# A change to a kernel

A Trainium2 kernel in raw Bass. Each change is traced through the code before it is run; then its result is given, and at the end why.

## The inputs

From the reference program:

~~~python
D_MODEL = 1024
BATCH = 1
SEQ = 256
DEPTH = 1
D_MIX = D_MODEL
D_ATT = D_MIX // 2
ATT_HEAD_DIM = 64
ATT_HEADS = D_ATT // ATT_HEAD_DIM
D_MLSTM = D_MIX - D_ATT
MLSTM_HEADS = 4
MLSTM_HEAD_DIM = D_MLSTM // MLSTM_HEADS
IN_WIDTH = 3 * D_ATT + 4 * D_MLSTM + 2 * MLSTM_HEADS
MOBA_BLOCK = 256
MOBA_TOPK = 3
MOBA_Q_CHUNK = 32
ROPE_THETA = 10000.0
MLSTM_CHUNK = 128
CONV_WIDTH = 4
N_GROUPS = 4
EXPERTS_PER_GROUP = 8
N_EXPERTS = N_GROUPS * EXPERTS_PER_GROUP
TOP_K_EXPERTS = 2
D_EXPERT = 512
MOE_BLOCK_ROWS = 256
NORM_EPS = 1e-6
NEG_INF = -1e30
DEPTH_2 = 2
N_MEM = 256
EPS = 1e-6
SEQ_WIDTH = 2 * D_MODEL
XA_HEADS = 4
XA_HEAD_DIM = D_MODEL // XA_HEADS
XA_WIDTH = XA_HEADS * XA_HEAD_DIM
MIX_WIDTH = SEQ_WIDTH + XA_WIDTH
GLA_HEADS = 4
GLA_DK = (D_MODEL // 2) // GLA_HEADS
GLA_DV = SEQ_WIDTH // GLA_HEADS
GLA_RANK = 16
GLA_TAU = 16.0
GLA_CHUNK = 64
S5_GROUP = 16
S5_GROUPS = SEQ_WIDTH // S5_GROUP
S5_STATE = 64
S5_CHUNK = 128
S5_DT_MIN = 1e-3
S5_DT_MAX = 1e-1
def setup_inputs(seed=0):
    out = dict(first_inputs(seed))
    for name, value in second_inputs(seed + 1).items():
        if name != "x":
            out[name + "_2"] = value
    return out
def setup_inputs(seed=0):
    import zlib
    import numpy as np
    out = dict(_drawn_inputs(seed))
    spreads = {}
    factors = {'norm1_g': 5.428,
     'conv_b': 8.0,
     'attn_out_g': 7.101,
     'mlstm_out_g': 8.0,
     'norm2_g': 3.912,
     'b_rg': 8.0,
     'b_re': 7.808,
     'norm_w_2': 3.109,
     'mem_norm_w_2': 8.0,
     'gla_gate_bias_2': 2.916,
     'gla_out_norm_w_2': 6.811,
     's5_lam_re_2': 200.0,
     's5_b_glu_2': 64.0,
     'final_norm_w_2': 22.489,
     's5_lam_im_2': 25.304,
     's5_log_step_2': 27.68,
     's5_b_re_2': 35.664,
     's5_b_im_2': 35.544,
     's5_c_re_2': 35.08,
     's5_c_im_2': 35.136}
    for name, (base, spread) in spreads.items():
        noise = np.random.default_rng([zlib.crc32(name.encode()), seed]).standard_normal(out[name].shape)
        drawn = base * np.exp(spread * noise) if base else spread * noise
        out[name] = jnp.asarray(drawn.astype(out[name].dtype))
    for name, factor in factors.items():
        out[name] = (out[name] * factor).astype(out[name].dtype)
    return out
~~~

## The kernel

This version passes the check below. Parts that the changes do not touch are left out, as marked.

~~~python
from contextlib import ExitStack
import numpy as np
import concourse.bass as bass
from concourse import mybir
F32 = mybir.dt.float32
I32 = mybir.dt.int32
U32 = mybir.dt.uint32
ALU = mybir.AluOpType
ACT = mybir.ActivationFunctionType
AX = mybir.AxisListType.X
P = 128
TOK = 256
TT = TOK // P
D = 1024
# ... lines 15 to 20 stand in the diff
TWO_PI = 2.0 * np.pi
TWO_PI_A = 6.28125
TWO_PI_B = float(np.float32(int((TWO_PI - TWO_PI_A) * 2 ** 21) / 2 ** 21))
TWO_PI_C = float(np.float32(TWO_PI - TWO_PI_A - TWO_PI_B))
ROUND = 12582912.0
N_ADA, N_IN, N_OUT, N_EXP = 12, 7, 2, 32
# ... lines 27 to 34 stand in the diff
T_S5_OUT = T_GLU + 8
# ... lines 36 to 44 stand in the diff
COLS = {}
_at = 0
for _name, _n in (("c", 8), ("b_ada", 32), ("norm1_g", 8), ("norm2_g", 8), ("conv_w", 32), ("conv_b", 8),
# ... lines 48 to 50 left out
N_COLS = _at
ROWS = {}
_at = 0
for _name, _n in (("b_g1", 1024), ("b_g2", 1024), ("attn_out_g", 512), ("mlstm_out_g", 512), ("norm_f_g", 1024),
                  ("b_router", 36), ("gla_bias", 512), ("gla_out_g", 512), ("final_norm", 1024)):
# ... lines 56 to 58 left out
class Core:
    def __init__(self, nc, ctx, dram):
        self.nc, self.ctx, self.dram = nc, ctx, dram
        self.ring = self.sb("ring", [P, RING, TILE])
        self.const = self.sb("const", [P, N_CONST])
        self.cols = self.sb("cols", [P, N_COLS])
        self.rows = self.sb("rows", [P, N_ROWS])
        self.x = self.sb("x", [P, TT, D])
        self.hT = self.sb("hT", [P, KD, TOK])
# ... lines 68 to 72 left out
        self.ps = ctx.enter_context(nc.psum_tensor("ps", [P, 8, 512], F32))
        self.stage_sems = None
        self.landed = [self.sem(f"weights_landed_{j}") for j in range(RING)]
        self.tile_done = self.sem("tile_done")
        self.stage_sems = []
    def sb(self, name, shape, dt=F32, ctx=None):
        return (ctx or self.ctx).enter_context(self.nc.sbuf_tensor(name, shape, dt))
    def sem(self, name):
        if self.stage_sems is None:
            return self.ctx.enter_context(self.nc.semaphore(name))
        self.stage_sems.append(self.nc.alloc_semaphore(name))
        return self.stage_sems[-1]
# ... lines 85 to 88 left out
    def c(self, name):
        a, b = CONSTS[name]
        return self.const[:, a:b]
# ... lines 92 to 99 left out
    def wait_tile(self, pe, n):
        pe.wait_ge(self.landed[n % RING], 16 * (n // RING + 1))
def bc(ap, axis, n):
    ap = ap.unsqueeze(axis)
    shape = list(ap.shape)
# ... lines 105 to 112 stand in the diff
    body = (n1 - n0) // RING
    if body > 1:
        with sp.Fori(0, body) as i:
            for j in range(RING):
                sp.wait_ge(k.tile_done, i * RING + (n0 + j - (RING - 1)))
                sp.dma_start(k.ring[:, (n0 + j) % RING, :],
                             k.dram["weights"][bass.ds(i * RING + (n0 + j), 1)].rearrange("a p n -> (a p) n")
                             ).then_inc(k.landed[(n0 + j) % RING], 16)
# ... lines 121 to 123 left out
def tm_tile(k, pe, n, lhs, out, k0=0):
# ... lines 125 to 127 left out
        for kk in range(KD):
            last = pe.matmul(out[:, t, :], lhs[:, k0 + kk, t * P:(t + 1) * P], w[:, kk, :],
                             start=(kk == 0), stop=(kk == KD - 1))
    last.then_inc(k.tile_done, 1)
def fm_tile(k, pe, n, rhs, out, k0=0):
# ... lines 133 to 135 left out
        for kk in range(KD):
            last = pe.matmul(out[:, f, :], w[:, kk, f * P:(f + 1) * P], rhs[:, k0 + kk, :],
                             start=(kk == 0), stop=(kk == KD - 1))
    last.then_inc(k.tile_done, 1)
# ... lines 140 to 144 left out
class NormT:
    def __init__(self, k, name, x, ctx, xn):
# ... lines 147 to 149 left out
        self.summed = k.sem(f"{name}_squares_summed")
        self.rstd_ready = k.sem(f"{name}_rstd_ready")
        self.scaled = k.sem(f"{name}_scaled")
        self.turned = k.sem(f"{name}_turned")
        self.done = k.sem(f"{name}_done")
    def act(self, act):
        for t in range(TT):
            act.activation(self.xn[:, t, :], self.x[:, t, :], ACT.Square,
                           accum_out=self.ss[:, t:t + 1]).then_inc(self.summed, 1)
    def pool(self, pool):
        pool.wait_ge(self.summed, TT)
        rsqrt_mean(self.k, pool, self.rstd[:], self.ss[:], D).then_inc(self.rstd_ready, 1)
# ... lines 162 to 169 left out
    def dve_out(self, dve, out, scale, shift=None):
        dve.wait_ge(self.turned, KD)
        src = self.k.ps[:, 0:4, :].rearrange("p b (f t) -> p (b f) t", f=2)
        for f in range(KD):
            dve.tensor_scalar(out[:, f, :], src[:, f, :], scale[:, f:f + 1],
                              None if shift is None else shift[:, f:f + 1], ALU.mult,
                              *(() if shift is None else (ALU.add,))).then_inc(self.done, 1)
# ... lines 177 to 180 left out
    return pool.tensor_tensor(out=out, in0=out, in1=k.c("minus_half")[:, 0:n], op=ALU.pow)
# ... lines 182 to 205 left out
def stage_modulation(k):
    nc, d = k.nc, k.dram
    with ExitStack() as ctx:
# ... lines 209 to 222 left out
        small_in, rows_in, x_in, mem_in, pos_in = (k.sem(s) for s in ("small_in", "rows_in", "x_in", "mem_in", "pos_in"))
        cexp_ready, csil_ready, row_out, angles_ready, tables_ready, cols_done = (
            k.sem(s) for s in ("cexp_ready", "csil_ready", "gate_rows_out", "angles_ready", "tables_ready", "cols_done"))
        mod_ps, row_ps = k.ps[:, 6, :], k.ps[:, 4:6, :]
        with nc.Block() as block:
            @block.sync
            def _(sp):
                sp.dma_start(k.cols[:], d["cols"]).then_inc(small_in, 16)
                sp.dma_start(k.const[:], d["consts"]).then_inc(small_in, 16)
                for n in range(RING):
                    sp.dma_start(k.ring[:, n, :], d["weights"][n]).then_inc(k.landed[n], 16)
                sp.dma_start(pos[:], d["positions"]).then_inc(pos_in, 16)
                sp.dma_start(mem[:], d["mem"]).then_inc(mem_in, 16)
                sp.dma_start(k.x[:], d["x"]).then_inc(x_in, 16)
                sp.dma_start(k.rows[:], d["rows"].partition_broadcast(P)).then_inc(rows_in, 16)
                stream(k, sp, T_ADA, T_ADA + N_ADA)
            @block.scalar
            def _(act):
                act.wait_ge(small_in, 32)
                act.activation(cexp[:], k.col("c", 0, KD), ACT.Exp, scale=-1.0).then_inc(cexp_ready, 1)
                act.wait_ge(mem_in, 16)
                norm_m.act(act)
                act.wait_ge(x_in, 16)
                norm_x.act(act)
                act.wait_ge(angles_ready, 2)
                act.activation(k.sin[:], red[:], ACT.Sin).then_inc(tables_ready, 1)
                act.activation(k.cos[:], redc[:], ACT.Sin).then_inc(tables_ready, 1)
            @block.gpsimd
            def _(pool):
                norm_m.pool(pool)
                norm_x.pool(pool)
            @block.vector
            def _(dve):
# ... lines 256 to 263 left out
                dve.sem_inc(row_out, 1)
# ... lines 265 to 268 left out
                    dve.tensor_scalar(ang[:, t, :], k.c("inv_freq"), posf[:, t:t + 1], None, ALU.mult)
# ... lines 270 to 276 left out
                for half, gate in enumerate(("b_g1", "b_g2")):
                    for j in range(2):
                        dve.wait_ge(k.tile_done, 6 * half + 5 + j)
# ... lines 280 to 321 left out
        def _(sp):
            sp.dma_start(a["w_gate"][:], k.dram["w_gate"]).then_inc(wg_in, 16)
            stream(k, sp, T_IN, T_IN + N_IN)
# ... lines 325 to 465 left out
def stage_conv(k, a):
    nc = k.nc
    with ExitStack() as ctx:
        acc = k.sb("conv_acc", [P, KD, TOK], ctx=ctx)
# ... lines 470 to 481 left out
            def _(pool):
                pool.memset(q4[:], 0.0).then_inc(arow, 1)
# ... lines 484 to 556 left out
            def _(pe):
                pe.wait_ge(m_ready, 1)
                pe.wait_ge(e_ready, 1)
                for t in range(TT):
                    last = pe.transpose(k.ps[:, t, 0:P], q4[:, t * P:(t + 1) * P], k.c("ident"))
                last.then_inc(quads_ready, 1)
def stage_mlstm(k, a):
    nc = k.nc
    with ExitStack() as ctx:
# ... lines 566 to 571 left out
        a_bc, masked, d_exp, s_raw, s_ready, kt, kw_ready, c_done, c_out, num0, num1, inter = (
            k.sem(s) for s in ("a_bc", "d_masked", "d_exp", "s_raw", "s_ready", "k_turned", "kw_ready", "c_done", "c_out",
# ... lines 574 to 579 left out
        acc = lambda i, h: k.ps[:, i + h // 2, 256 * (h % 2):256 * (h % 2) + 129]
# ... lines 581 to 609 left out
            def _(act):
                act.wait_ge(masked, 1)
                for h in range(4):
                    for t in range(TT):
                        s = slice(t * P, (t + 1) * P)
                        last = act.activation(dm[:, h, s], dm[:, h, s], ACT.Exp, bias=b_col(h, t))
                last.then_inc(d_exp, 1)
# ... lines 617 to 621 left out
                    last = dve.tensor_tensor(dm[:, :, s], abc[:, :, s], bc(k.c("causal_t"), 1, 4), ALU.add)
# ... lines 623 to 655 left out
def stage_out_projection(k, a):
    nc = k.nc
    with ExitStack() as ctx:
# ... lines 659 to 666 left out
        squares, rstd_ready, sig_exp, mix_ready, mix_turned, mixT_ready, x_ready, logits, router_in = (
            k.sem(s) for s in ("mix_squares", "head_rstd_ready", "sig_exp", "mix_ready", "mix_turned", "mixT_ready",
                               "x_ready", "logits_done", "router_in"))
        tps = k.ps[:, 0:4, :].rearrange("p b (f t) -> p (b f) t", f=2)
        groups = ((0, 512, 64, 0, 8, "attn_out_g"), (512, 1024, 128, 8, 12, "mlstm_out_g"))
        with nc.Block() as block:
# ... lines 673 to 679 stand in the diff
                act.wait_ge(x_ready, 1)
                norm.act(act)
            @block.gpsimd
# ... lines 683 to 688 left out
                    last = pool.tensor_tensor(out=rstd[:, t, :], in0=rstd[:, t, :], in1=k.c("minus_half")[:, 0:12],
                                              op=ALU.pow)
# ... lines 691 to 693 left out
            def _(dve):
# ... lines 695 to 717 left out
                for n in range(N_OUT):
                    dve.wait_ge(k.tile_done, T_OUT + n + 1)
# ... lines 720 to 728 left out
            def _(pe):
# ... lines 730 to 735 left out
                pe.wait_ge(norm.done, KD)
                pe.wait_ge(router_in, 16)
                for t in range(TT):
                    for kk in range(KD):
                        last = pe.matmul(k.ps[:, 4 + t, 0:36], k.hT[:, kk, t * P:(t + 1) * P], w_router[:, kk, :],
# ... lines 741 to 764 stand in the diff
                dve.drain()
                dve.tensor_copy(g8[:, :, 0:4], a["logits"][:, :, 0:4])
                dve.drain()
# ... lines 768 to 770 left out
                for t in range(TT):
                    dve.max_index(gi[:, t, :], gm[:, t, :], g8[:, t, :])
                    dve.tensor_scalar(ge[:, t, :], a["logits"][:, t, 0:4], gm[:, t, 0:1], None, ALU.subtract)
                dve.drain()
# ... lines 775 to 781 stand in the diff
                                      a["logits"][:, t, 4:36].rearrange("p (g e) -> p g e", g=4),
                                      bc(gmask[:, t, :], 2, 8), ALU.mult)
                dve.drain()
                dve.tensor_scalar(gmask[:], gmask[:], -NEG, NEG, ALU.mult, ALU.add)
# ... lines 786 to 790 left out
                for t in range(TT):
                    dve.max(et[:, t, :], em[:, t, :])
                dve.drain()
                for t in range(TT):
                    dve.max_index(ei[:, t, :], et[:, t, :], em[:, t, :])
# ... lines 796 to 801 stand in the diff
                dve.drain()
                dve.tensor_tensor(w1[:], w1[:], gs[:], ALU.mult)
                dve.drain()
                dve.reciprocal(w1[:], w1[:])
                dve.drain()
# ... lines 807 to 878 stand in the diff
        xn = k.sb("xn2", [P, TT, D], ctx=ctx)
        f = NormT(k, "norm_f", k.x, ctx, xn)
        g = NormT(k, "gla_norm", k.x, ctx, xn)
        x_ready, x_normed = k.sem("moe_added"), k.sem("x_normed")
        with nc.Block() as block:
            @block.vector
            def _(dve):
                dve.tensor_tensor(a["moe"][:], a["moe"][:], bc(k.row("b_g2"), 1, TT), ALU.mult)
                dve.drain()
                dve.tensor_tensor(k.x[:], k.x[:], a["moe"][:], ALU.add).then_inc(x_ready, 1)
# ... lines 889 to 897 left out
            def _(act):
                act.wait_ge(x_ready, 1)
                f.act(act)
                act.wait_ge(x_normed, 1)
                g.act(act)
            @block.gpsimd
            def _(pool):
                f.pool(pool)
                g.pool(pool)
            @block.tensor
            def _(pe):
                g.pe(pe)
def first_block(k):
    stage_modulation(k)
    with ExitStack() as ctx:
        a = {
# ... lines 914 to 918 left out
            "gate_rows": k.sb("gate_rows", [4, 2, TOK], ctx=ctx),
            "a_rows": k.sb("a_rows", [4, TOK], ctx=ctx),
            "gcol": k.sb("gcol", [P, TT, P], ctx=ctx),
# ... lines 922 to 933 stand in the diff
        stage_first_end(k, a)
def stage_tiles(k, name, first, specs, sp_extra=None, pe_extra=None, dve_extra=None):
    outs = {e: k.sem(f"{name}_out_{e}") for e in ("dve", "act")}
    nth = [sum(s[3] == spec[3] for s in specs[:m + 1]) for m, spec in enumerate(specs)]
    with k.nc.Block() as block:
        @block.sync
        def _(sp):
            if sp_extra:
                sp_extra(sp)
            stream(k, sp, first, first + len(specs))
        @block.tensor
        def _(pe):
            for m, (kind, src, k0, _engine, _write) in enumerate(specs):
                if m >= 3:
                    pe.wait_ge(outs[specs[m - 3][3]], nth[m - 3])
                if kind == "tm":
                    tm_tile(k, pe, first + m, src, pair(k, m), k0)
                else:
                    fm_tile(k, pe, first + m, src, pair_fm(k, m), k0)
            if pe_extra:
                pe_extra(pe)
        def write_out(engine, which):
            for m, (kind, _src, _k0, owner, write) in enumerate(specs):
                if owner == which:
                    engine.wait_ge(k.tile_done, first + m + 1)
                    write(engine, pair(k, m) if kind == "tm" else pair_fm(k, m)).then_inc(outs[which], 1)
        @block.vector
        def _(dve):
            write_out(dve, "dve")
            if dve_extra:
                dve_extra(dve)
        @block.scalar
        def _(act):
            write_out(act, "act")
# ... lines 968 to 976 left out
def stage_gla_gate(k, a):
    with ExitStack() as ctx:
# ... lines 979 to 983 left out
        r_done, rT_ready, g_pre, abs_ready, log_ready, g_ready, cum_done, exp_done, dec_ready, turned = (
            k.sem(s) for s in ("r_done", "rT_ready", "g_pre", "g_abs_ready", "g_log_ready", "g_ready", "cum_done",
                               "decay_exp_done", "decayed", "gla_turned"))
        q, key = a["qk"][:, :, 0:512], a["qk"][:, :, 512:1024]
        with k.nc.Block() as block:
# ... lines 989 to 1011 left out
            def _(act):
# ... lines 1013 to 1020 left out
                act.activation(a["decay"][:], k.ps[:, 6, 0:16], ACT.Exp).then_inc(exp_done, 1)
            @block.vector
            def _(dve):
# ... lines 1024 to 1035 left out
                dve.wait_ge(exp_done, 1)
# ... lines 1037 to 1043 left out
def stage_gla(k, a):
    HT = TOK // 2
    with ExitStack() as ctx:
# ... lines 1047 to 1049 left out
        att_done, att_ready, upd_done, state_ready, tile_out, o_ready, o_copied, summed, rstd_ready, o_normed, turned, gated = (
            k.sem(s) for s in ("att_done", "att_ready", "state_update_done", "state_ready", "o_tile_out", "o_ready",
# ... lines 1052 to 1055 left out
        with k.nc.Block() as block:
            @block.tensor
            def _(pe):
# ... lines 1059 to 1078 left out
                for t in range(TT):
# ... lines 1080 to 1090 left out
                    last.then_inc(o_ready, 1) if t else pe.sem_inc(o_ready, 1)
# ... lines 1092 to 1131 left out
            def _(act):
                act.wait_ge(tile_out, 1)
                act.wait_ge(o_copied, 1)
                for t in range(TT):
                    for h in range(4):
                        i = 4 * t + h
                        act.activation(junk[:], v[:, t, h * 512:(h + 1) * 512], ACT.Square,
                                       accum_out=ss[:, i:i + 1]).then_inc(summed, 1)
                        act.drain()
            @block.gpsimd
            def _(pool):
                pool.wait_ge(summed, 8)
                rsqrt_mean(k, pool, rstd[:], ss[:], 512).then_inc(rstd_ready, 1)
def stage_memory_attention(k, a, name):
    with ExitStack() as ctx:
# ... lines 1147 to 1150 left out
        scored, max_ready, exp_done, p_ready, turned, pT_ready, out_done = (
# ... lines 1152 to 1178 left out
            def _(act):
                act.wait_ge(max_ready, 1)
                for i in range(8):
                    last = act.activation(p[:, i, :], s_ps[:, i, :], ACT.Exp, bias=mx[:, i:i + 1], scale=1.0 / 16.0,
                                          accum_out=rs[:, i:i + 1])
                last.then_inc(exp_done, 1)
# ... lines 1185 to 1203 left out
def gla_layer(k):
    with ExitStack() as ctx:
        sb = lambda n, s: k.sb(n, s, ctx=ctx)
        a = {"zT": sb("gla_zT", [P, 24, TOK])}
        with ExitStack() as mid:
            sm = lambda n, s: k.sb(n, s, ctx=mid)
            a |= {"xqT": sm("gla_xqT", [P, 8, TOK]), "kmT": sm("gla_kmT", [P, 8, TOK]), "vm": sm("gla_vm", [P, TT, 1024])}
            with ExitStack() as inner:
# ... lines 1212 to 1215 left out
                def load(sp):
                    sp.dma_start(a["w_rank"][:], k.dram["w_rank"]).then_inc(low_in, 16)
                    sp.dma_start(a["w_up"][:], k.dram["w_up"]).then_inc(low_in, 16)
                    sp.wait_ge(low_in, 32)
# ... lines 1220 to 1241 left out
        def _(act):
            norm.act(act)
        @block.gpsimd
        def _(pool):
            norm.pool(pool)
        @block.vector
        def _(dve):
            norm.dve_scale(dve)
            norm.dve_out(dve, k.hT, gain)
        @block.tensor
        def _(pe):
            norm.pe(pe)
# ... lines 1254 to 1256 left out
        sb = lambda name, w: k.sb(name, [P, w], ctx=ctx)
# ... lines 1258 to 1265 left out
            def _(sp):
                for dst, name in ((lr, "lam_re_f"), (li, "lam_im_f"), (ls, "log_step_f"), (lrs, "lam_re_s"),
                                  (lis, "lam_im_s"), (lss, "log_step_s")):
                    sp.dma_start(dst[:], k.dram[name]).then_inc(lam_in, 16)
            @block.scalar
            def _(act):
                act.wait_ge(lam_in, 96)
                act.activation(dt[:], ls[:], ACT.Exp)
                act.activation(lss[:], lss[:], ACT.Exp).then_inc(dt_ready, 1)
                act.wait_ge(args_ready, 1)
                act.activation(mag[:], mag[:], ACT.Exp)
                act.activation(a["decay"][:], a["decay"][:], ACT.Exp)
                act.activation(s[:], th[:], ACT.Sin)
                act.activation(c[:], c[:], ACT.Sin).then_inc(trig_ready, 1)
# ... lines 1280 to 1316 left out
def stage_s5_scan(k, a):
    with ExitStack() as ctx:
        sb = lambda name, s: k.sb(name, s, ctx=ctx)
# ... lines 1320 to 1325 left out
        bb_ready, bu_done, u_staged, frac_ready, trig, x_ready, y_done, y_out = (
            k.sem(f"s5_{x}") for x in ("b_bar_ready", "bu_done", "u_staged", "frac_ready", "trig", "x_ready", "y_done", "y_out"))
        iota = bc(k.c("iota256"), 1, 4)
        with k.nc.Block() as block:
            @block.sync
            def _(sp):
                with sp.Fori(0, 8) as i:
                    for j in range(2):
                        f = i * 2 + j
                        sp.wait_ge(y_out, i * 2 + (1 + j))
                        sp.dma_start(braw[:, j], k.dram["s5_b"][bass.ds(f, 1)].rearrange("a p c s -> (a p) c s")).then_inc(bc_in[j], 16)
                        sp.dma_start(craw[:, j], k.dram["s5_c"][bass.ds(f, 1)].rearrange("a p q c h -> (a p) q c h")).then_inc(bc_in[j], 16)
# ... lines 1338 to 1358 left out
            def _(pe):
                with pe.Fori(0, 8) as i:
                    for j in range(2):
# ... lines 1362 to 1374 left out
                        last.then_inc(y_done, 1)
            @block.scalar
            def _(act):
                with act.Fori(0, 8) as i:
                    for j in range(2):
                        act.wait_ge(frac_ready, i * 2 + (1 + j))
                        act.activation(sin[:], frac[:], ACT.Sin, scale=6.2831845)
                        act.activation(cos[:], ang[:], ACT.Sin, scale=-6.2831845, bias=a["half_pi"][:]).then_inc(trig, 1)
            @block.vector
            def _(dve):
                dve.sem_inc(y_out, 2)
                with dve.Fori(0, 8) as i:
                    for j in range(2):
                        dve.tensor_tensor(ang[:], bc(a["turns"][:, bass.ds(i * 8 + 4 * j, 4)], 2, TOK), iota, ALU.mult)
                        dve.tensor_copy(a["u_stage"][:, j, :], a["uT"][:, bass.ds(i * 2 + j, 1), :].rearrange("p a t -> p (a t)")).then_inc(u_staged, 1)
# ... lines 1390 to 1421 left out
                        dve.wait_ge(y_done, i * 2 + (1 + j))
                        u = a["uT"][:, bass.ds(i * 2 + j, 1), :].rearrange("p a t -> p (a t)")
                        dve.scalar_tensor_tensor(out=u, in0=u, scalar=k.cols[:, bass.ds(i * 2 + (COLS["s5_d"][0] + j), 1)],
                                                 in1=k.ps[:, 4 + j, 0:TOK], op0=ALU.mult, op1=ALU.add).then_inc(y_out, 1)
def stage_glu_gate(k, a):
    sig_ready, gated = k.sem("sig_ready"), k.sem("y_gated")
    with k.nc.Block() as block:
        @block.scalar
        def _(act):
            for f in range(16):
                act.activation(a["glu"][:, f, :], a["glu"][:, f, :], ACT.Sigmoid, bias=k.col("s5_b_glu", f)).then_inc(sig_ready, 1)
        @block.vector
        def _(dve):
            z = a["zT"][:, 0:16, :]
            dve.tensor_tensor(z, z, a["uT"][:], ALU.mult)
            dve.wait_ge(sig_ready, 16)
            dve.drain()
            dve.tensor_tensor(z, z, a["glu"][:], ALU.mult)
# ... lines 1440 to 1442 left out
        def _(act):
            act.activation(a["uT"][:], a["uT"][:], ACT.Gelu_apprx_tanh)
# ... lines 1445 to 1457 left out
                def _(dve):
                    dve.memset(a["half_pi"][:], float(np.pi / 2))
# ... lines 1460 to 1487 left out
            def _(act):
                norm.act(act)
            @block.gpsimd
            def _(pool):
                norm.pool(pool)
            @block.vector
            def _(dve):
                dve.wait_ge(norm.rstd_ready, 1)
                for t in range(TT):
                    dve.scalar_tensor_tensor(out=k.x[:, t, :], in0=k.x[:, t, :], scalar=norm.rstd[:, t:t + 1],
                                             in1=k.row("final_norm"), op0=ALU.mult, op1=ALU.mult)
# ... lines 1499 to 1507 left out
def store(k, out):
    stored = k.sem("stored")
    with k.nc.Block() as block:
        @block.sync
        def _(sp):
            sp.dma_start(out.rearrange("a (t p) d -> p (a t) d", p=P), k.x[:]).then_inc(stored, 16)
            sp.wait_ge(stored, 16)
def constants():
    c = np.zeros((P, N_CONST), np.float32)
    p = np.arange(P)
    def put(name, value):
        a, b = CONSTS[name]
        c[:, a:b] = np.asarray(value, np.float32).reshape(P, -1)
    put("ident", np.eye(P))
    q = p[:, None, None] + P * np.arange(TT)[None, :, None]
# ... lines 1523 to 1529 stand in the diff
    put("one_hot4", hot)
    same = p[:, None] // 64 == p[None, :] // 64
    put("chunk_tri", same & (p[:, None] <= p[None, :]))
    put("chunk_suffix", same & (p[:, None] > p[None, :]))
# ... lines 1534 to 1539 stand in the diff
    def feature(v):
        v = v.reshape(16, 8, 1, -1)
        return np.broadcast_to(v, (16, 8, 16, v.shape[-1])).transpose(1, 2, 0, 3).reshape(P, -1)
# ... lines 1543 to 1558 left out
def kernel(**inputs):
# ... lines 1560 to 1562 left out
    def wide(w, rows=1024, width=512):
# ... lines 1564 to 1570 left out
    groups = [
        ada, wide(w_in[:, :3584]), wide(g["w_out"][0]),
        np.stack([g["w1"][0].reshape(N_EXP, KD, P, 512).transpose(0, 2, 1, 3).reshape(N_EXP, P, TILE),
                  g["w3"][0].reshape(N_EXP, KD, P, 512).transpose(0, 2, 1, 3).reshape(N_EXP, P, TILE),
                  g["w2"][0].reshape(N_EXP, 4, P, 1024).transpose(0, 2, 1, 3).reshape(N_EXP, P, TILE)],
                 axis=1).reshape(3 * N_EXP, P, TILE),
# ... lines 1577 to 1582 stand in the diff
        return v.reshape(n, P).T
    cols = np.zeros((P, N_COLS), np.float32)
    def put_col(name, value):
# ... lines 1586 to 1596 left out
    put_col("s5_d", by_feature(g["s5_d_2"][0], 16))
    put_col("s5_b_glu", by_feature(g["s5_b_glu_2"][0], 16))
    put_col("b_gate", g["b_gate"][0].reshape(2, 4).T)
# ... lines 1600 to 1606 stand in the diff
        "w_router": np.concatenate([g["w_rg"][0], g["w_re"][0]], axis=1).reshape(KD, P, 36).transpose(1, 0, 2),
        "w_rank": gla[:, 3072:3088].reshape(KD, P, 16).transpose(1, 0, 2), "w_up": g["gla_w_gate_up_2"][0],
        **s5_arrays(g),
    }
    nc = bacc.Bacc("TRN2", target_bir_lowering=False, num_devices=1)
    fed, dram = {}, {}
    for name, value in arrays.items():
        fed[f"in_{name}"] = np.ascontiguousarray(value)
        dram[name] = nc.dram_tensor(f"in_{name}", value.shape, mybir.dt.from_np(value.dtype), kind="ExternalInput").ap()
# ... lines 1616 to 1618 left out
~~~

## The check

Each version is built for the chip and then run in the instruction-level simulator with its race detector on. The run must end, and the outputs must be finite and agree with the reference within bounds. A version can fail by a data race, a semaphore race, a deadlock, NaN or inf, wrong values, a read of memory that it has not written, or a refusal by the build. The simulator fills memory that was never written with NaN and refuses most reads of bytes that still belong to an earlier tile. The race detector takes semaphore waits and drains, with what follows from them, as order. Queue order serves between TensorE's matmuls and transposes, except in the row-tile case below; on another engine it does not order a compute instruction's write after an earlier compute instruction's read, whatever the distance. It also counts as data races, when nothing orders them, two engines on one PSUM bank and 32-partition quadrant, reads included; two matmuls from different row tiles of one tiling mode into one bank and quadrant; and two Pool instructions in which different Q7 cores both read or both write the same 16 partitions, the cores being counted from each operand's start partition. A wait on an engine's compute instruction covers its earlier compute instructions. Most reads of SBUF or PSUM bytes last written under another tensor's name are refused, padding included.

## Change 1, to the kernel above

~~~diff
--- before.py
+++ after.py
@@ -15,6 +15,7 @@
 KD = D // P
 EPS = 1e-6
 NEG = -1e30
+SLOTS = 64
 RING = 3
 TILE = 4096
 PI = 3.1415925
@@ -27,8 +28,7 @@
 T_ADA = 0
 T_IN = T_ADA + N_ADA
 T_OUT = T_IN + N_IN
-T_MOE = T_OUT + N_OUT
-T_GLA = T_MOE + 3 * N_EXP
+T_GLA = T_OUT + N_OUT
 T_GLA_OUT = T_GLA + 18
 T_S5 = T_GLA_OUT + 6
 T_GLU = T_S5 + 16
@@ -36,9 +36,10 @@
 T_END = T_S5_OUT + 6
 CONSTS = {}
 _at = 0
-for _name, _n in (("ident", 128), ("causal", 512), ("causal_t", 128), ("inv_freq", 32), ("iota32", 32),
+for _name, _n in (("ident", 128), ("causal", 512), ("causal_t", 128), ("inv_freq", 32), ("iota64", 64),
                   ("one_hot4", 512), ("chunk_tri", 128), ("chunk_suffix", 128), ("chunk_ind", 2),
-                  ("iota256", 256), ("minus_half", 16)):
+                  ("iota256", 256), ("minus_half", 16),
+                  ("before", 128), ("ones", 128), ("slot_limits", 3)):
     CONSTS[_name] = (_at, _at + _n)
     _at += _n
 N_CONST = _at
@@ -105,8 +106,9 @@
     shape[axis] = n
     return ap.broadcast_to(shape)
 def stream(k, sp, used_from, used_to):
-    n0, n1 = max(used_from, 1) + RING - 1 if used_from else RING, min(used_to + RING, T_END)
-    n0 = used_from + RING
+    n0, n1 = used_from + RING, min(used_to + RING, T_END)
+    if used_to < T_GLA:
+        n1 = min(n1, T_GLA)
     def load(n, j):
         sp.wait_ge(k.tile_done, n - (RING - 1))
         sp.dma_start(k.ring[:, j, :], k.dram["weights"][n]).then_inc(k.landed[j], 16)
@@ -673,7 +675,9 @@
             @block.sync
             def _(sp):
                 sp.dma_start(w_router[:], k.dram["w_router"]).then_inc(router_in, 16)
-                stream(k, sp, T_OUT, T_OUT + N_OUT)
+                for j in range(RING):
+                    sp.wait_ge(k.tile_done, T_GLA - RING + j + 1)
+                    sp.dma_start(k.ring[:, j, :], k.dram["experts"][j]).then_inc(a["expert_landed"][j], 16)
             @block.scalar
             def _(act):
                 act.activation(sig[:], a["o_m"][:], ACT.Exp, scale=-1.0).then_inc(sig_exp, 1)
@@ -741,24 +745,31 @@
                                          start=(kk == 0), stop=(kk == KD - 1))
                 last.then_inc(logits, 1)
 def stage_route(k, a):
-    nc = k.nc
     with ExitStack() as ctx:
-        g8 = k.sb("g8", [P, TT, 8], ctx=ctx)
-        gm = k.sb("g_top", [P, TT, 8], ctx=ctx)
-        gi = k.sb("g_idx", [P, TT, 8], U32, ctx=ctx)
-        gf = k.sb("g_idx_f", [P, TT, 8], ctx=ctx)
-        ge = k.sb("g_exp", [P, TT, 4], ctx=ctx)
-        gs = k.sb("g_sum", [P, TT], ctx=ctx)
-        gmask = k.sb("g_mask", [P, TT, 4], ctx=ctx)
-        em = k.sb("e_masked", [P, TT, 32], ctx=ctx)
-        et = k.sb("e_top", [P, TT, 8], ctx=ctx)
-        ei = k.sb("e_idx", [P, TT, 8], U32, ctx=ctx)
-        ef = k.sb("e_idx_f", [P, TT, 8], ctx=ctx)
-        dl = k.sb("e_gap", [P, TT], ctx=ctx)
-        w1 = k.sb("w_first", [P, TT], ctx=ctx)
-        w2 = k.sb("w_second", [P, TT], ctx=ctx)
-        gap_ready, exp_done = k.sem("gap_ready"), k.sem("route_exp_done")
-        with nc.Block() as block:
+        sb = lambda name, s, dt=F32: k.sb(name, s, dt, ctx=ctx)
+        g8, gm, gi, gf = sb("g8", [P, TT, 8]), sb("g_top", [P, TT, 8]), sb("g_idx", [P, TT, 8], U32), sb("g_idx_f", [P, TT, 8])
+        ge, gs, gmask = sb("g_exp", [P, TT, 4]), sb("g_sum", [P, TT]), sb("g_mask", [P, TT, 4])
+        em, et = sb("e_masked", [P, TT, 32]), sb("e_top", [P, TT, 8])
+        ei, ef = sb("e_idx", [P, TT, 8], U32), sb("e_idx_f", [P, TT, 8])
+        dl, w1, w2 = sb("e_gap", [P, TT]), sb("w_first", [P, TT]), sb("w_second", [P, TT])
+        is1, is2, chosen = sb("is_first", [P, TT, 32]), sb("is_second", [P, TT, 32]), sb("chosen", [P, TT, 32])
+        over, most = sb("over", [P, 3]), sb("most", [P, 1])
+        gap_ready, exp_done, chosen_ready, ranked, h_turned = (
+            k.sem(s) for s in ("gap_ready", "route_exp_done", "chosen_ready", "ranked", "h_turned_back"))
+        with k.nc.Block() as block:
+            @block.tensor
+            def _(pe):
+                for t in range(TT):
+                    for f in range(KD):
+                        last = pe.transpose(k.ps[:, 2 * t + f // 4, (f % 4) * P:(f % 4 + 1) * P],
+                                            k.hT[:, f, t * P:(t + 1) * P], k.c("ident"))
+                last.then_inc(h_turned, 1)
+                pe.wait_ge(chosen_ready, 1)
+                pe.matmul(k.ps[:, 4, 0:32], k.c("before"), chosen[:, 0, :], start=True, stop=True)
+                pe.matmul(k.ps[:, 4, 32:64], k.c("before"), chosen[:, 1, :], start=True, stop=False)
+                pe.matmul(k.ps[:, 4, 32:64], k.c("ones"), chosen[:, 0, :], start=False, stop=True)
+                pe.matmul(k.ps[:, 5, 0:32], k.c("ones"), chosen[:, 0, :], start=True, stop=False)
+                pe.matmul(k.ps[:, 5, 0:32], k.c("ones"), chosen[:, 1, :], start=False, stop=True).then_inc(ranked, 1)
             @block.vector
             def _(dve):
                 dve.memset(g8[:], -3e38)
@@ -775,7 +786,7 @@
                 dve.tensor_copy(gf[:], gi[:])
                 dve.drain()
                 for t in range(TT):
-                    dve.tensor_scalar(gmask[:, t, :], k.c("iota32")[:, 0:4], gf[:, t, 0:1], None, ALU.is_equal)
+                    dve.tensor_scalar(gmask[:, t, :], k.c("iota64")[:, 0:4], gf[:, t, 0:1], None, ALU.is_equal)
                 dve.drain()
                 for t in range(TT):
                     dve.tensor_tensor(em[:, t, :].rearrange("p (g e) -> p g e", g=4),
@@ -796,6 +807,12 @@
                 dve.tensor_tensor(dl[:], et[:, :, 1], et[:, :, 0], ALU.subtract).then_inc(gap_ready, 1)
                 dve.drain()
                 dve.tensor_copy(ef[:], ei[:])
+                dve.drain()
+                for t in range(TT):
+                    dve.tensor_scalar(is1[:, t, :], k.c("iota64")[:, 0:32], ef[:, t, 0:1], None, ALU.is_equal)
+                    dve.tensor_scalar(is2[:, t, :], k.c("iota64")[:, 0:32], ef[:, t, 1:2], None, ALU.is_equal)
+                dve.drain()
+                dve.tensor_tensor(chosen[:], is1[:], is2[:], ALU.add).then_inc(chosen_ready, 1)
                 dve.wait_ge(exp_done, 1)
                 dve.tensor_reduce(gs[:], ge[:], AX, ALU.add)
                 dve.tensor_scalar(w1[:], dl[:], 1.0, None, ALU.add)
@@ -807,72 +824,177 @@
                 dve.tensor_tensor(w2[:], w1[:], dl[:], ALU.mult)
                 dve.drain()
                 for t in range(TT):
-                    dve.tensor_scalar(a["comb"][:, t, :], k.c("iota32"), ef[:, t, 0:1], w1[:, t:t + 1], ALU.is_equal, ALU.mult)
-                    dve.tensor_scalar(em[:, t, :], k.c("iota32"), ef[:, t, 1:2], w2[:, t:t + 1], ALU.is_equal, ALU.mult)
-                dve.drain()
-                dve.tensor_tensor(a["comb"][:], a["comb"][:], em[:], ALU.add)
-                dve.memset(a["moe"][:], 0.0)
+                    dve.tensor_scalar(is1[:, t, :], is1[:, t, :], w1[:, t:t + 1], None, ALU.mult)
+                    dve.tensor_scalar(is2[:, t, :], is2[:, t, :], w2[:, t:t + 1], None, ALU.mult)
+                dve.drain()
+                dve.tensor_tensor(a["comb"][:, :, 0:N_EXP], is1[:], is2[:], ALU.add)
+                dve.wait_ge(ranked, 1)
+                r = a["rank"][:, :, 0:N_EXP]
+                dve.scalar_tensor_tensor(out=r, in0=k.ps[:, 4, 0:64].rearrange("p (t e) -> p t e", t=TT), scalar=1.0,
+                                         in1=chosen[:], op0=ALU.add, op1=ALU.mult)
+                dve.tensor_reduce(most[:], k.ps[:, 5, 0:32], AX, ALU.max)
+                dve.drain()
+                dve.tensor_scalar(r, r, -1.0, None, ALU.add)
+                dve.tensor_tensor(over[:], most[:].broadcast_to([P, 3]), k.c("slot_limits"), ALU.is_gt)
+                dve.drain()
+                dve.tensor_scalar(a["rank"][:, :, N_EXP:N_EXP + 1], a["rank"][:, :, 0:1], -float(SLOTS), None, ALU.add)
+                dve.tensor_copy(a["comb"][:, :, N_EXP:N_EXP + 1], a["comb"][:, :, 0:1])
+                dve.tensor_reduce(most[:], over[:], AX, ALU.add)
+                dve.drain()
+                dve.tensor_scalar(a["passes"][:], most[:], 1.0, None, ALU.add)
             @block.scalar
             def _(act):
                 act.wait_ge(gap_ready, 1)
                 act.activation(ge[:], ge[:], ACT.Exp)
                 act.activation(dl[:], dl[:], ACT.Exp).then_inc(exp_done, 1)
+                act.wait_ge(h_turned, 1)
+                act.copy(a["h2"][:], k.ps[:, 0:4, :].rearrange("p (t b) c -> p t (b c)", t=TT))
 def stage_experts(k, a):
-    nc = k.nc
     with ExitStack() as ctx:
-        gate = k.sb("gate", [P, 4, TOK], ctx=ctx)
-        act_t = k.sb("act_t", [P, 4, TOK], ctx=ctx)
-        silu_done, a_ready, y_done, y_out = (k.sem(s) for s in ("silu_done", "act_ready", "y_done", "y_out"))
-        h1, h3 = (k.ps[:, 2 * i:2 * i + 2, :].rearrange("p b (f t) -> p (b f) t", f=2) for i in range(2))
-        y = k.ps[:, 4:8, :].rearrange("p (n t) c -> p n t c", n=2)
-        t0 = T_MOE // RING
-        with nc.Block() as block:
+        sb = lambda name, s: k.sb(name, s, ctx=ctx)
+        sel, selw = sb("sel", [P, TT, SLOTS]), sb("sel_weighted", [P, TT, SLOTS])
+        selT = sb("selT", [SLOTS, 2, TOK])
+        xg = sb("x_gathered", [P, KD, SLOTS])
+        gate, act_t = sb("gate", [P, 4, SLOTS]), sb("act_t", [P, 4, SLOTS])
+        y = sb("y_slots", [SLOTS, D])
+        names = ("sel_ready", "xg_done", "xg_ready", "silu_done", "act_ready", "selT_done", "selT_ready", "scattered",
+                 "y_ready", "moe_zeroed", "moe_summed")
+        sel_ready, xg_done, xg_ready, silu_done, act_ready, selT_done, selT_ready, scattered, y_ready, zeroed, summed = (
+            k.sem(n) for n in names)
+        done, landed = a["expert_tile_done"], a["expert_landed"]
+        acc = k.ps[:, 0:4, :].rearrange("p (t n) c -> p t n c", t=TT)
+        xg_ps = k.ps[:, 4, :].rearrange("p (f s) -> p f s", f=KD)
+        h1, h3 = (k.ps[:, 5, 256 * i:256 * i + 256].rearrange("p (f s) -> p f s", f=4) for i in range(2))
+        selT_ps = k.ps[0:SLOTS, 5, 0:TOK]
+        y_ps = k.ps[0:SLOTS, 6:8, :]
+        def passes(eng):
+            return eng.value_load(a["passes"][0:1, 0:1], min_val=1, max_val=TOK // SLOTS)
+        with k.nc.Block() as block:
             @block.sync
             def _(sp):
-                stream(k, sp, T_MOE, T_GLA)
+                n_pass = passes(sp)
+                def load(step, e):
+                    for j in range(RING):
+                        sp.wait_ge(done, step * 3 + (j - 2))
+                        sp.dma_start(k.ring[:, j, :],
+                                     k.dram["experts"][bass.ds(e * 3 + j, 1)].rearrange("a p n -> (a p) n")
+                                     ).then_inc(landed[j], 16)
+                with sp.Fori(0, n_pass) as p:
+                    with sp.Fori(1, N_EXP) as e:
+                        load(p * N_EXP + e, e)
+                    with sp.If(p < n_pass - 1):
+                        for j in range(RING):
+                            sp.wait_ge(done, p * (3 * N_EXP) + (3 * N_EXP + j - 2))
+                            sp.dma_start(k.ring[:, j, :], k.dram["experts"][j]).then_inc(landed[j], 16)
+                for j in range(RING):
+                    sp.wait_ge(done, n_pass * (3 * N_EXP) + (j - 2))
+                    sp.dma_start(k.ring[:, j, :], k.dram["weights"][T_GLA + j]).then_inc(k.landed[j], 16)
             @block.tensor
             def _(pe):
-                with pe.Fori(0, N_EXP) as e:
-                    for j, out in ((0, h1), (1, h3)):
-                        pe.wait_ge(k.landed[j], e * 16 + 16 * (t0 + 1))
-                        pe.wait_ge(a_ready, e + 1)
-                        w = k.ring[:, j, :].rearrange("p (k n) -> p k n", k=KD)
-                        for f in range(4):
-                            for kk in range(KD):
-                                last = pe.matmul(out[:, f, :], w[:, kk, f * P:(f + 1) * P], k.hT[:, kk, :],
-                                                 start=(kk == 0), stop=(kk == KD - 1))
-                        last.then_inc(k.tile_done, 1)
-                    pe.wait_ge(k.landed[2], e * 16 + 16 * (t0 + 1))
-                    pe.wait_ge(a_ready, e + 2)
-                    pe.wait_ge(y_out, e + 1)
-                    w = k.ring[:, 2, :].rearrange("p (k n) -> p k n", k=4)
-                    for n in range(2):
+                n_pass = passes(pe)
+                def gather():
+                    for f in range(KD):
                         for t in range(TT):
-                            for f in range(4):
-                                last = pe.matmul(y[:, n, t, :], act_t[:, f, t * P:(t + 1) * P], w[:, f, n * 512:(n + 1) * 512],
-                                                 start=(f == 0), stop=(f == 3))
-                    last.then_inc(k.tile_done, 1)
+                            last = pe.matmul(xg_ps[:, f, :], a["h2"][:, t, f * P:(f + 1) * P], sel[:, t, :],
+                                             start=(t == 0), stop=(t == TT - 1))
+                    last.then_inc(xg_done, 1)
+                def turn_selection():
+                    for t in range(TT):
+                        last = pe.transpose(selT_ps[:, t * P:(t + 1) * P], selw[:, t, :], k.c("ident"))
+                    last.then_inc(selT_done, 1)
+                def scatter(b, start=False, stop=False):
+                    for t in range(TT):
+                        for n in range(2):
+                            last = pe.matmul(acc[:, t, n, :], selT[:, b, t * P:(t + 1) * P], y[:, n * 512:(n + 1) * 512],
+                                             start=start, stop=stop, skip_group_check=True)
+                    return last
+                pe.wait_ge(zeroed, 1)
+                scatter(1, start=True)
+                pe.wait_ge(sel_ready, 1)
+                gather()
+                turn_selection()
+                with pe.Fori(0, n_pass) as p:
+                    with pe.Fori(0, N_EXP // 2) as i:
+                        for b in range(2):
+                            s = p * N_EXP + i * 2 + b
+                            pe.wait_ge(xg_ready, s + 1)
+                            pe.wait_ge(selT_ready, s + 1)
+                            for j, out in ((0, h1), (1, h3)):
+                                pe.wait_ge(landed[j], s * 16 + 16)
+                                w = k.ring[:, j, :].rearrange("p (k n) -> p k n", k=KD)
+                                for f in range(4):
+                                    for kk in range(KD):
+                                        last = pe.matmul(out[:, f, :], w[:, kk, f * P:(f + 1) * P], xg[:, kk, :],
+                                                         start=(kk == 0), stop=(kk == KD - 1))
+                                last.then_inc(done, 1)
+                            pe.wait_ge(sel_ready, s + 2)
+                            gather()
+                            pe.wait_ge(y_ready, s + 1)
+                            scatter(1 - b).then_inc(scattered, 1)
+                            pe.wait_ge(act_ready, s + 2)
+                            turn_selection()
+                            pe.wait_ge(landed[2], s * 16 + 16)
+                            w = k.ring[:, 2, :].rearrange("p (k n) -> p k n", k=4)
+                            for n in range(2):
+                                for f in range(4):
+                                    last = pe.matmul(y_ps[:, n, :], act_t[:, f, :], w[:, f, n * 512:(n + 1) * 512],
+                                                     start=(f == 0), stop=(f == 3))
+                            last.then_inc(done, 1)
+                pe.wait_ge(y_ready, n_pass * N_EXP + 1)
+                scatter(1, stop=True).then_inc(summed, 1)
             @block.scalar
             def _(act):
-                with act.Fori(0, N_EXP) as e:
-                    act.wait_ge(k.tile_done, e * 3 + T_MOE + 1)
-                    act.wait_ge(a_ready, e + 1)
-                    act.activation(gate[:], h1, ACT.Silu).then_inc(silu_done, 1)
+                n_pass = passes(act)
+                act.wait_ge(zeroed, 1)
+                act.wait_ge(selT_done, 1)
+                act.copy(selT[:, 0, :], selT_ps[:]).then_inc(selT_ready, 1)
+                with act.Fori(0, n_pass) as p:
+                    with act.Fori(0, N_EXP // 2) as i:
+                        for b in range(2):
+                            s = p * N_EXP + i * 2 + b
+                            act.wait_ge(done, s * 3 + 1)
+                            act.wait_ge(act_ready, s + 1)
+                            act.activation(gate[:], h1, ACT.Silu).then_inc(silu_done, 1)
+                            act.wait_ge(scattered, s + 1)
+                            act.wait_ge(selT_done, s + 2)
+                            act.copy(selT[:, 1 - b, :], selT_ps[:]).then_inc(selT_ready, 1)
+                            act.wait_ge(done, s * 3 + 3)
+                            act.copy(y[:].rearrange("p (n c) -> p n c", n=2), y_ps[:]).then_inc(y_ready, 1)
             @block.vector
             def _(dve):
-                dve.sem_inc(a_ready, 1)
-                dve.sem_inc(y_out, 1)
-                with dve.Fori(0, N_EXP) as e:
-                    dve.wait_ge(silu_done, e + 1)
-                    dve.wait_ge(k.tile_done, e * 3 + T_MOE + 2)
-                    dve.tensor_tensor(act_t[:], gate[:], h3, ALU.mult).then_inc(a_ready, 1)
-                    dve.wait_ge(k.tile_done, e * 3 + T_MOE + 3)
+                n_pass = passes(dve)
+                def select(e):
                     for t in range(TT):
-                        for n in range(2):
-                            o = a["moe"][:, t, n * 512:(n + 1) * 512]
-                            last = dve.scalar_tensor_tensor(out=o, in0=y[:, n, t, :], in1=o, op0=ALU.mult, op1=ALU.add,
-                                                            scalar=a["comb"][:, t, bass.ds(e, 1)])
-                    last.then_inc(y_out, 1)
+                        r = a["rank"][:, t, e]
+                        dve.tensor_scalar(sel[:, t, :], k.c("iota64"), r, None, ALU.is_equal)
+                        last = dve.tensor_scalar(selw[:, t, :], k.c("iota64"), r, a["comb"][:, t, e], ALU.is_equal, ALU.mult)
+                    return last
+                dve.memset(y[:], 0.0)
+                dve.memset(selT[:], 0.0)
+                dve.drain()
+                dve.sem_inc(zeroed, 1)
+                dve.sem_inc(y_ready, 1)
+                dve.sem_inc(act_ready, 1)
+                select(slice(0, 1)).then_inc(sel_ready, 1)
+                dve.wait_ge(xg_done, 1)
+                dve.tensor_copy(xg[:], xg_ps[:]).then_inc(xg_ready, 1)
+                with dve.Fori(0, n_pass) as p:
+                    with dve.Fori(0, N_EXP // 2) as i:
+                        for b in range(2):
+                            s = p * N_EXP + i * 2 + b
+                            dve.wait_ge(xg_done, s + 1)
+                            dve.wait_ge(selT_done, s + 1)
+                            select(bass.ds(i * 2 + (b + 1), 1)).then_inc(sel_ready, 1)
+                            dve.wait_ge(silu_done, s + 1)
+                            dve.wait_ge(done, s * 3 + 2)
+                            dve.tensor_tensor(act_t[:], gate[:], h3, ALU.mult).then_inc(act_ready, 1)
+                            dve.wait_ge(xg_done, s + 2)
+                            dve.tensor_copy(xg[:], xg_ps[:]).then_inc(xg_ready, 1)
+                    dve.drain()
+                    dve.tensor_scalar(a["rank"][:], a["rank"][:], -float(SLOTS), None, ALU.add)
+                    dve.drain()
+                dve.wait_ge(summed, 1)
+                dve.tensor_copy(a["moe"][:].rearrange("p t (n c) -> p t n c", n=2), acc[:])
 def stage_first_end(k, a):
     nc = k.nc
     with ExitStack() as ctx:
@@ -922,12 +1044,17 @@
             "mix": k.sb("mix", [P, TT, D], ctx=ctx),
             "logits": k.sb("logits", [P, TT, 36], ctx=ctx),
         }
+        a["expert_landed"] = [k.sem(f"expert_landed_{j}") for j in range(RING)]
+        a["expert_tile_done"] = k.sem("expert_tile_done")
         stage_in_projection(k, a)
         stage_attention(k, a)
         stage_conv(k, a)
         stage_mlstm(k, a)
         stage_out_projection(k, a)
-        a["comb"] = k.sb("comb", [P, TT, 32], ctx=ctx)
+        a["comb"] = k.sb("comb", [P, TT, N_EXP + 1], ctx=ctx)
+        a["rank"] = k.sb("rank", [P, TT, N_EXP + 1], ctx=ctx)
+        a["passes"] = k.sb("passes", [P, 1], I32, ctx=ctx)
+        a["h2"] = k.sb("h2", [P, TT, D], ctx=ctx)
         a["moe"] = k.sb("moe", [P, TT, D], ctx=ctx)
         stage_route(k, a)
         stage_experts(k, a)
@@ -1523,7 +1650,7 @@
     put("causal", np.where(np.arange(TOK)[None, None, :] <= q, 0.0, NEG))
     put("causal_t", np.where(p[:, None] <= p[None, :], 0.0, NEG))
     put("inv_freq", np.tile(np.float32(10000.0) ** (-np.arange(32, dtype=np.float32) / np.float32(32)), (P, 1)))
-    put("iota32", np.tile(np.arange(32), (P, 1)))
+    put("iota64", np.tile(np.arange(64), (P, 1)))
     hot = np.zeros((P, 4, P))
     for h in range(4):
         hot[h, h] = 1.0
@@ -1534,6 +1661,9 @@
     put("chunk_ind", p[:, None] // 64 == np.arange(2)[None, :])
     put("iota256", np.tile(np.arange(TOK), (P, 1)))
     put("minus_half", np.full((P, 16), -0.5))
+    put("before", p[:, None] < p[None, :])
+    put("ones", np.ones((P, P)))
+    put("slot_limits", np.tile(SLOTS * np.arange(1, 4), (P, 1)))
     return c
 def s5_arrays(g):
     lam_re, lam_im, step = g["s5_lam_re_2"][0], g["s5_lam_im_2"][0], g["s5_log_step_2"][0]
@@ -1577,6 +1707,7 @@
         wide(gla[:, :3072]), wide(gla[:, 3088:]), kv[0], wide(g["w_out_2"][0]),
         wide(g["s5_w_in_2"][0]), kv[1], wide(g["s5_w_glu_2"][0]), wide(g["w_out_2"][1]),
     ]
+    experts = groups.pop(3)
     weights = np.concatenate(groups, axis=0)
     assert weights.shape[0] == T_END
     def by_feature(v, n):
@@ -1600,7 +1731,7 @@
     rows = np.concatenate([b_ada[2], b_ada[5], g["attn_out_g"][0], g["mlstm_out_g"][0], g["norm_f_g"], g["b_rg"][0],
                            g["b_re"][0], g["gla_gate_bias_2"][0], g["gla_out_norm_w_2"][0], g["final_norm_w_2"]])
     arrays = {
-        "weights": weights, "cols": cols, "rows": rows, "consts": constants(),
+        "weights": weights, "experts": experts, "cols": cols, "rows": rows, "consts": constants(),
         "positions": g["positions"].reshape(TT, P).T,
         "x": g["x"].reshape(TT, P, D).transpose(1, 0, 2), "mem": g["mem_2"].reshape(TT, P, D).transpose(1, 0, 2),
         "w_gate": w_in[:, 3584:].reshape(KD, P, 8).transpose(1, 0, 2),
~~~

### Trace

1. The hunks in order.
- Constants: `SLOTS = 64`; expert tiles leave the weight stream, so `T_GLA = 21`; `iota64`, `before`, `ones`, `slot_limits` are added.
- `stream`: `n1` is clamped to `T_GLA`.
- `stage_out_projection`: SP loads expert 0 into ring slots 0 to 2 on `expert_landed`.
- `stage_route`: transposes of `hT` into banks 0 to 3, rank matmuls into banks 4 and 5, new `h2`, `rank`, `passes`, and `comb` widened to `N_EXP + 1` columns.
- `stage_experts`: gather and scatter form; `acc` in banks 0 to 3, `xg_ps` bank 4, `h1`, `h3` and `selT_ps` bank 5, `y_ps` banks 6 and 7.
- `first_block` and host: new semaphores and tensors, `experts = groups.pop(3)`.

2. Stream numbers. `T_IN = 12`, `T_OUT = 19`, `T_GLA = 21`. `stream(12, 19)` gives `n0 = 15`, `n1 = min(22, 21) = 21`, so tiles 15 to 20 load. Body = 2. Tiles 19 and 20 arrive, and tile 21 does not. The expert preload waits `tile_done >= 19, 20, 21` for slots 0, 1, 2, whose last tenants are tiles 18, 19, 20. Each wait is that tenant's completion. `k.landed[j]` has 7 loads (112) before the final GLA loads, which make 128; `wait_tile(21)` asks 16·(7+1) = 128. `tile_done` stays at 21 through the experts, as `stage_tiles` with `first = 21` needs. The helper that releases stage semaphores is left out, so the lifetime of `expert_landed` is not traced.

3. Route, banks 0 to 3. Transpose (t, f) lands in bank `2t + f//4`. ScalarE copies after `h_turned >= 1`, as `p (t b) c -> p t (b c)`, which gives token-major `h2`. VectorE touches only banks 4 and 5 here. Is a TensorE write to bank 4 or 5 in the way? It is a different bank from the ScalarE copy, so the pair is clean.

4. Route, rank. Matmul 1 writes bank 4 columns 0:32 as a finished group. Matmul 2 has `start=True` and clears the bank's bits; the Trainium skill, "PSUM — Partial Sum Buffer", states that this clears bits and leaves data. Columns 0:32 survive, and matmul 3 adds onto 32:64. `(count + 1) * chosen - 1` gives a slot number or -1. `ranked` precedes both PSUM reads. `is1` is rescaled after `exp_done` and several drains, behind its read for `chosen`. Column 32 holds `rank[0] - 64`, expert 0 of the next pass. `passes` = 1 + number of limits 64, 128, 192 exceeded, within 1 to 4.

5. Semaphore counts in the experts, with step s.
- `done` rises by 3 per step: 3s+1 (`h1`), 3s+2 (`h3`), 3s+3 (`y_ps`).
- SP, step 1: waits `done >= 1, 2, 3` for slots 0, 1, 2, the completions of step 0's three tiles. The pass seam waits 96p+94, +95, +96, which are step 31's values for p = 0. The final loads use `n_pass*96 - 2` up to `n_pass*96`, the last values reached.
- `landed[j]`: 16 from the preload, plus 16 per step; TensorE asks 16s+16.
- `sel_ready`, `xg_done`, `xg_ready`, `selT_done`, `selT_ready`, `act_ready`, `y_ready` each take 1 in the prologue and 1 per step. `y_ready` ends at 32·n_pass + 1, the value of the final wait.

No wait asks for an unreachable value, and step 0 runs through: `sel_ready` 2 needs `xg_done` 1 and `selT_done` 1; `act_ready` 2 needs `silu_done` 1 and `done` 2.

6. `sel`, `selw`, `xg`, `selT`, `y`. The select of step s waits `xg_done >= s+1` and `selT_done >= s+1`, the last TensorE readers of `sel` and `selw`. The `xg` copy waits `xg_done >= s+2`; that gather follows the `h3` matmuls that read `xg` in the TensorE queue, and a wait covers earlier instructions. The next gather overwrites bank 4 after `xg_ready >= s+1`. ScalarE writes `selT[:, 1-b]` after `scattered >= s+1`, the scatter that read it. `y` is rewritten after `done >= 3s+3`, later than that scatter. `y_ps` is rewritten after `y_ready >= s+1`. The memsets are drained before `zeroed`. Each of these closes on the quoted wait.

7. Accumulation in `acc`. The first `scatter(1, start=True)` multiplies zeros with one matmul per bank 0 to 3, setting all bits. No other `start` touches those banks. The last step 31 has b = 1, so the final `scatter(1)` pairs `selT[:, 1]` with the last `y`. The scatter contracts over partitions 0 to 63 only, always from partition 0, so one row tile is in use.

8. Bank 5 has three tenants: `h1` at columns 0:256, `h3` at 256:512, `selT_ps` at partitions 0:64, columns 0:256. `turn_selection` overwrites `h1` after `act_ready >= s+2`, which follows `silu_done` and the VectorE read of `h3`. The `h1` matmuls of step s wait `selT_ready >= s+1`, the ScalarE copy out of `selT_ps`, which itself follows `selT_done` and so `act_ready`. VectorE reads `h3` after `silu_done`, so the two readers are ordered. These reuses hold.

9. Does the Silu read overlap the `h3` matmuls? Step 0, TensorE: the 32 `h1` matmuls end with `last.then_inc(done, 1)`, so `done = 1`. The `j = 1` trip has one wait, `pe.wait_ge(landed[j], s * 16 + 16)`, met by the preload, and then writes `k.ps[:, 5, 256:512]` on all 128 partitions. ScalarE waits `done >= 1` and `act_ready >= 1`; the second was met by `dve.sem_inc(act_ready, 1)` in the prologue. It then runs `act.activation(gate[:], h1, ACT.Silu)`, reading `k.ps[:, 5, 0:256]` on all 128 partitions. ScalarE does not wait for `done >= 2`. TensorE has no wait on `silu_done`, and `landed[1]` derives from `done` of the previous step only. The first TensorE wait that follows from the Silu is `act_ready >= s+2`, after the `h3` matmuls. In the passing code `h1` had banks 0 and 1 and `h3` banks 2 and 3, so the same overlap was across banks. The Trainium skill, "PSUM — Partial Sum Buffer", states that a TensorE write and a ScalarE read on one bank and quadrant collide even at disjoint columns. The check counts that pair as a data race, and it is unordered in every step, beginning with s = 0.

10. Remaining places. `sem_inc` after `drain` in the prologue is tied to a drain. The rank shift by -64 sits between two drains, and the overwrite of `sel` and `xg` follows waits through TensorE. Space: `h2` adds 8 KiB per partition, constants add (32+128+128+3)·4 = 1164 bytes, the expert stage uses about 10 KiB against 8 KiB before; the total cannot be formed from the printed lines. On nested `Fori` with a loaded bound, `sp.If`, and a float result written to the int32 `passes`, the Trainium skill does not say.

11. Weighing. Counts, slot reuse and the arithmetic hold. A build refusal over registers, space or the dynamic loops is possible but not shown by any printed line. The certain fault is step 9: ScalarE's Silu read of `h1` and TensorE's writes of `h3` share bank 5 with nothing ordering them, on every schedule, first at expert 0. The forecast is a data race of the PSUM bank kind.

Verdict before the run: it fails with a data race (chance of passing: 4 in 100).

### Result

The version failed with a data race.

~~~text
PsumBankConflict: PSUM bank conflict (core 0): Activation READ(ps) and the earlier PE WRITE(ps) both use PSUM bank 5, partitions 0-31, and nothing orders them: the earlier instruction is PE instruction #767 and engine Activation is only synchronized with PE instructions through #757.
Prior Instruction I-1713 :  PE Matmult out=[dt.float32@ps_set+2880:[[4096, 128], [1, 64]]] in=[dt.float32@x_gathered_set+64:[[512, 128], [1, 64]], dt.float32@ring_set+4736:[[12288, 128], [1, 128]]] start_tensor_calc=False stop_tensor_calc=False tile_size=(128, 128) tile_position=(0, 0) 
Current Instruction I-1931 : ACT Activation wait:S[act_ready]>=R[Activation_tmp_1928] out=[dt.float32@gate_set:[[256, 128], [1, 256]]] in=[dt.float32@ps_set+2560:[[4096, 128], [1, 256]], 0, 1, 0] func=ActivationFunctionType.Silu  update:S[silu_done]++1
~~~

## Why change 1 failed

Another version passed the same check. Against the failing version (the hunks that bear on the fault; 6 others are left out):

~~~diff
--- before.py
+++ after.py
@@ -909,6 +909,7 @@
                                              start=start, stop=stop, skip_group_check=True)
                     return last
                 pe.wait_ge(zeroed, 1)
+                pe.sem_inc(done, 2)
                 scatter(1, start=True)
                 pe.wait_ge(sel_ready, 1)
                 gather()
@@ -947,18 +948,18 @@
                 n_pass = passes(act)
                 act.wait_ge(zeroed, 1)
                 act.wait_ge(selT_done, 1)
-                act.copy(selT[:, 0, :], selT_ps[:]).then_inc(selT_ready, 1)
+                act.copy(selT[:, 0, :], selT_ps[0:SLOTS, :]).then_inc(selT_ready, 1)
                 with act.Fori(0, n_pass) as p:
                     with act.Fori(0, N_EXP // 2) as i:
                         for b in range(2):
                             s = p * N_EXP + i * 2 + b
-                            act.wait_ge(done, s * 3 + 1)
+                            act.wait_ge(done, s * 3 + 4)
                             act.wait_ge(act_ready, s + 1)
                             act.activation(gate[:], h1, ACT.Silu).then_inc(silu_done, 1)
                             act.wait_ge(scattered, s + 1)
                             act.wait_ge(selT_done, s + 2)
-                            act.copy(selT[:, 1 - b, :], selT_ps[:]).then_inc(selT_ready, 1)
-                            act.wait_ge(done, s * 3 + 3)
+                            act.copy(selT[:, 1 - b, :], selT_ps[0:SLOTS, :]).then_inc(selT_ready, 1)
+                            act.wait_ge(done, s * 3 + 5)
                             act.copy(y[:].rearrange("p (n c) -> p n c", n=2), y_ps[:]).then_inc(y_ready, 1)
             @block.vector
             def _(dve):
~~~

`h1` and `h3` now share PSUM bank 5, at columns 0:256 and 256:512. The rule comes from the Trainium skill, "PSUM — Partial Sum Buffer": two engines on one bank and quadrant collide even at disjoint columns. The message applies the same rule.

I-1931, the Silu, reads `ps_set+2560` (5·512), which is `h1`. I-1713 writes `ps_set+2880`, column 320, the `f = 1` slice of `h3`. Its ring offset 4736 = 4096 + 512 + 128 gives slot 1, `kk = 1`, `f = 1`: the tenth `h3` matmul, matching #767 − #757 = 10. ScalarE's `act.wait_ge(done, s * 3 + 1)` is met by the last `h1` matmul, so no wait covers the `h3` matmuls. The passing kernel also waited for `h1` alone, but held `h1` in banks 0–1 and `h3` in banks 2–3.

In the repair, `pe.sem_inc(done, 2)` only shifts the count: `h1` ends at 3s+3, `h3` at 3s+4, `y_ps` at 3s+5. `act.wait_ge(done, s * 3 + 4)` then holds the Silu until `h3` is complete. TensorE's next write to bank 5, `turn_selection`, waits `act_ready >= s + 2`, which follows the Silu. This cures the fault.

A chip would be harmed too: by that page, an overlap raises `PSUM_COLLISION` and colliding reads return wrong data (not run).

The trace in hindsight. Step 9 decided it, with the right pair, bank and missing wait. One count is false: step 10's "the expert stage uses about 10 KiB" is 512 + 512 + 2048 + 2048 + 1024 + 1024 + 4096 = 11264 bytes, 11 KiB. Step 11's "first at expert 0" is likely; the message prints no step number.

The failing version built and ran into `stage_experts`, which settles step 10's doubts about space, nested `Fori` and `sp.If` for the build. Step 2 left the lifetime of `expert_landed` open on left-out lines; the other version passed, but six of its hunks are not printed, so the point stays open for this version. The trace named no second fault.

To carry over. When a change packs two PSUM results into one bank, check that each ScalarE or VectorE read of either is ordered against every TensorE write to that bank and quadrant, the read after the write or the write after the read, not only against the write of the columns it reads.
